# A change to a kernel

A Trainium2 kernel in raw Bass. Each change is traced through the code before it is run; then its result is given, and at the end why.

## The inputs

From the reference program:

~~~python
D_MODEL = 1024
BATCH = 1
SEQ = 256
DEPTH = 2
N_MIXERS = 2
N_LAYERS_A = (DEPTH + 1) // 2
N_LAYERS_B = DEPTH // 2
A_HEADS = 4
A_QK_DIM = D_MODEL // (2 * A_HEADS)
A_V_DIM = D_MODEL // A_HEADS
A_CHUNK = 128
A_HQ = A_HEADS * A_QK_DIM
A_HV = A_HEADS * A_V_DIM
A_IN_COLS = 2 * A_HQ + 2 * A_HV + 2 * A_HEADS
B_HEADS = 8
B_HEAD_DIM = D_MODEL // (2 * B_HEADS)
B_V_DIM = 2 * B_HEAD_DIM
B_ROT_DIM = B_HEAD_DIM // 4
ROPE_THETA = 500000.0
Q_BLOCK = 128
B_IN_COLS = 3 * D_MODEL
N_EXPERTS = 16
N_GROUPS = 4
EXPERTS_PER_GROUP = N_EXPERTS // N_GROUPS
TOP_K = 2
D_EXPERT = 512
MOE_BLOCK = 128
EPS = 1e-6
RW_HEADS = 8
RW_HEAD = 64
RW_DIM = RW_HEADS * RW_HEAD
RW_LORA_W = 64
RW_LORA_A = 64
RW_LORA_G = 128
RW_SPLITS = [RW_DIM, 2 * RW_DIM, 3 * RW_DIM, 3 * RW_DIM + RW_LORA_W,
             3 * RW_DIM + RW_LORA_W + RW_LORA_A]
SG_GROUPS = 4
SG_CHUNK = 128
SG_GROUP_DIM = 128
SG_DIM = SG_GROUPS * SG_GROUP_DIM
AB_IN_DIM = AB_SHIFT_DIM + 2 * SG_DIM
MLA_HEADS = 16
def setup_inputs(seed=0):
    out = dict(first_inputs(seed))
    for name, value in second_inputs(seed + 1).items():
        if name != "x":
            out[name + "_2"] = value
    return out
def setup_inputs(seed=0):
    import zlib
    import numpy as np
    out = dict(_drawn_inputs(seed))
    spreads = {}
    factors = {'a_h_norm': 3.146,
     'b_q_norm': 5.425,
     'b_k_norm': 7.773,
     'b_lam_k1': 2.699,
     'b_lam_k2': 3.351,
     'b_o_norm': 3.678,
     'rw_w2_2': 8.0,
     'rw_a0_2': 2.877,
     'rw_k_k_2': 8.0,
     'rw_k_a_2': 4.887,
     'rw_gn_g_2': 8.0,
     'rw_gn_b_2': 7.707,
     'sg_ln_g_2': 8.0,
     'sg_ln_b_2': 8.0,
     'sg_b_2': 2.749,
     'mla_q_norm_2': 8.0,
     'mla_kv_norm_2': 8.0,
     'moe_b_group_2': 8.0,
     'moe_b_expert_2': 8.0}
    for name, (base, spread) in spreads.items():
        noise = np.random.default_rng([zlib.crc32(name.encode()), seed]).standard_normal(out[name].shape)
        drawn = base * np.exp(spread * noise) if base else spread * noise
        out[name] = jnp.asarray(drawn.astype(out[name].dtype))
    for name, factor in factors.items():
        out[name] = (out[name] * factor).astype(out[name].dtype)
    return out
~~~

## The kernel

This version passes the check below. Parts that the changes do not touch are left out, as marked.

~~~python
from contextlib import ExitStack, contextmanager
import math
import numpy as np
import concourse.bass as bass
from concourse import mybir
F32 = mybir.dt.float32
I32 = mybir.dt.int32
ALU = mybir.AluOpType
ACT = mybir.ActivationFunctionType
AX_X = mybir.AxisListType.X
P = 128
D = 1024
KT = D // P
S = 256
TT = S // P
RING = 6
SLOT = 4096
BUF = 2048
# ... lines 19 to 28 left out
EPS_COL, LN_EPS_COL, GN_EPS_COL, ONE_COL, WARM_COL = 26, 27, 28, 29, 30
CAP = 64
NARROW = 32
FIXED = 2
MAXLEFT = 14
def shape_constants():
# ... lines 35 to 76 left out
    names, at, parts = {}, 0, []
# ... lines 78 to 81 left out
    return names, np.ascontiguousarray(np.concatenate(parts, axis=1))
# ... lines 83 to 107 left out
STAGE_SEMS = [0]
@contextmanager
def stage(nc, tag, names):
    names = names.split()
    first = STAGE_SEM0 if STAGE_SEMS[0] != STAGE_SEM0 else STAGE_SEM_END - len(names)
    STAGE_SEMS[0] = first
    with ExitStack() as held:
        sems = [held.enter_context(nc.semaphore(f"{tag}_{n}", num=first + i)) for i, n in enumerate(names)]
        with nc.Block() as block:
            yield (block, *sems)
        nc.gpsimd.sem_clear(range(first, first + len(names)))
# ... lines 119 to 139 left out
class Chip:
    def __init__(self, nc, t, ctx, cnames):
        self.nc, self.t = nc, t
        def sb(name, shape, dt=F32):
            return ctx.enter_context(nc.sbuf_tensor(name, shape, dt))
        self.ring = sb("ring", [P, RING, SLOT])
        self.X = sb("X", [P, KT, S])
        self.H = sb("H", [P, KT, S])
        self.big = sb("scratch", [P, NBUF * BUF])
        self.B = [self.big[:, i * BUF:(i + 1) * BUF] for i in range(NBUF)]
        self.PS = ctx.enter_context(nc.psum_tensor("PS", [P, 8, BANK], F32))
        self.vec = sb("vec", [P, NVEC])
        self.mod = sb("mod", [P, 96])
        self.small = sb("small", [P, 64])
        self.route = sb("route", [P, 136 + S])
        self.later_in = ctx.enter_context(nc.semaphore("later_in"))
        self.later = 0
        self.left = sb("left", [1, 64], I32)
        self.act_rows = sb("act_rows", [P, 512])
        self.late = sb("late", [P, BUF])
        self.ada_win = self.late[:, 0:KT * 63].rearrange("p (k n) -> p k n", k=KT)
        self.ada_ones = sb("ada_ones", [P, 63])
        self.ident = sb("ident", [P, P])
        self.ones = sb("ones", [P, P])
        self.ones64 = sb("ones64", [P, P])
        self.consts = t["consts"]
        self.cnames = cnames
        self.slot_loaded = [ctx.enter_context(nc.semaphore(f"slot_loaded{i}")) for i in range(RING)]
        self.slot_free = [ctx.enter_context(nc.semaphore(f"slot_free{i}")) for i in range(RING)]
        self.plan = []
        self.used = 0
        self.spare_loaded = [ctx.enter_context(nc.semaphore(f"spare_loaded{i}")) for i in range(3)]
# ... lines 172 to 177 stand in the diff
    def v(self, name, j=0, w=1):
        at, _ = VCOL[name]
        return self.vec[:, at + j:at + j + w]
    def const(self, name):
        at, w = self.cnames[name]
        return self.consts[:, at:at + w]
    def row(self, name, j=0, w=None):
        at, ww = RCOL[name]
        w = ww if w is None else w
        return self.t["rows"][0:1, at + j:at + j + w].to_broadcast([P, w])
    def unit(self, u):
        _, a, b = self.plan[u].shape
        return self.ring[:, u % RING, 0:a * b].rearrange("p (a b) -> p a b", b=b)
    def loaded(self, eng, u):
        eng.wait_ge(self.slot_loaded[u % RING], 16 * (u // RING + 1))
    def freed(self, u):
        return self.slot_free[u % RING]
    def load(self, sp, v):
        if v >= len(self.plan) or v in self.dynamic:
            return
        if v >= RING:
            sp.wait_ge(self.slot_free[v % RING], v // RING)
        sp.dma_start(self.unit(v), self.plan[v]).then_inc(self.slot_loaded[v % RING], 16)
    def spare(self, i):
        x, at = self.spare_plan[self.spare_used][i]
# ... lines 203 to 208 left out
    def catch_up(self, sp, most=RING):
        for v in self.pending[:most]:
            self.load(sp, v)
        self.pending = self.pending[most:]
# ... lines 213 to 215 left out
def w_units(w, widths=None):
    k, n = w.shape
    v = w.rearrange("(k p) n -> p k n", p=P)
    out, at = [], 0
    widths = widths or [min(SLOT // (k // P), n)] * (n // min(SLOT // (k // P), n))
    for b in widths:
        out.append(v[:, :, at:at + b])
        at += b
    assert at == n
    return out
def project(C, tag, tiles, units, evict, on="act", nb=4, loads=(), late={}, late_evict=None,
# ... lines 227 to 233 left out
    with stage(nc, tag, "chain summed evicted late_evicted aside reply landed") as (
# ... lines 235 to 247 left out
        def gone(eng, i):
            if i in late:
                eng.wait_ge(late_evicted, sum(j in late for j in range(i + 1)))
            else:
                eng.wait_ge(evicted, sum(j not in late for j in range(i + 1)))
        @block.tensor
        def _(pe):
            seen = -1
            for i, (u, pairs, M, N) in enumerate(tiles):
                if i in tensor_at:
                    tensor_at[i](pe, aside, reply)
                if u is not None and u > seen:
                    C.loaded(pe, u0 + u)
                    seen = u
                if i >= nb:
                    gone(pe, i - nb)
                if late.get(i) is not None:
                    gone(pe, late[i]) if late[i] >= 0 else pe.wait_ge(aside, -late[i])
# ... lines 266 to 311 left out
def cm_tiles(C, u, x, cols=None, m=P, kt=KT, at=0):
    w = C.unit(C.used + u)
    cols = cols or w.shape[2] - at
    return [(u, [(w[:, k, at + j * m:at + (j + 1) * m], x[:, k, :]) for k in range(kt)], m, S)
            for j in range(cols // m)]
def tm_tiles(C, u, x, kt=KT, cols=slice(None)):
    w = C.unit(C.used + u)
    return [(u, [(x[:, k, tt * P:(tt + 1) * P], w[:, k, cols]) for k in range(kt)], P, w[:, 0, cols].free_size())
            for tt in range(TT)]
def norm(C, tag, src, groups, per, mat, n, eps, sq, out, post=None, affine=None, center=None, floor=None,
         setup=None, loads=(), before=None, ahead=(), router=None, fill=None, fill_mid=None):
# ... lines 323 to 327 left out
    banks = groups // gb
# ... lines 329 to 334 left out
        sums, means = view(0), view(4)
# ... lines 336 to 448 left out
    def __init__(self, outputs, groups, scores=None):
        self.outputs, self.groups, self.scores = outputs, groups, scores
# ... lines 451 to 458 left out
def modulated_norm(C, tag, gain, shift, scale, loads=(), before=None, ahead=(), router=None):
# ... lines 460 to 467 left out
def layer_norm(C, tag, src, g, b, loads=(), before=None, ahead=(), router=None, fill=None, fill_mid=None):
# ... lines 469 to 471 left out
def ada_unit(C, pe, at, u, last_u=23):
# ... lines 473 to 484 left out
        last = C.nc.vector.tensor_scalar(acc, w[:, k, :], c, None, ALU.mult) if k == 0 else \
# ... lines 486 to 491 left out
        last = C.nc.tensor.matmul(C.PS[:, bank, at + j:at + j + 1], fold[:, j * P:(j + 1) * P], C.ones[:, 0:1],
                                  start=True, stop=True)
# ... lines 494 to 498 left out
def begin(C):
    nc, t = C.nc, C.t
    rows = C.B[8][:, 512:1024]
    gain, shift, scale = C.v("norm1", 0, 8), C.mod[:, 0:8], C.mod[:, 8:16]
    a, r, SQ = C.small[:, 0:KT], C.B[1][:, 0:S], tiles3(C.B[0])
    first = [(C.vec[:, :], t["vec"]), (C.ident[:, :], C.const("ident")), (C.ones[:, :], C.const("ones"))]
    later = [(C.ones64[:, :], C.const("ones64"))] + mlstm_loads(C)
    names = "chain small_in x_in cleared silu windowed squared square_sum logged root scaled summed taken turned modulated"
    with stage(nc, "begin", names) as (block, chain, small_in, x_in, cleared, silu, windowed, squared, square_sum, logged,
# ... lines 508 to 524 left out
        def _(act):
            act.wait_ge(small_in, 16 * len(first))
# ... lines 527 to 533 left out
            nc.scalar.activation(r, C.PS[:, 0, 0:S], ACT.Ln, scale=1.0 / D, bias=C.small[:, EPS_COL:EPS_COL + 1]).then_inc(logged, 1)
            act.wait_ge(logged, 1)
            nc.scalar.activation(r, r, ACT.Exp, scale=-0.5).then_inc(root, 1)
            act.wait_ge(summed, 1)
            nc.scalar.copy(rows, C.PS[:, ADA_BANK, :]).then_inc(taken, 1)
# ... lines 539 to 542 left out
        def _(pe):
# ... lines 544 to 553 left out
            pe.wait_ge(taken, 1)
# ... lines 555 to 558 left out
        def _(dve):
# ... lines 560 to 570 left out
            for k in range(KT):
                nc.vector.scalar_tensor_tensor(C.H[:, k, :], C.X[:, k, :], gain[:, k:k + 1], r, ALU.mult, ALU.mult).then_inc(scaled, 1)
# ... lines 573 to 579 left out
            dve.sem_inc(modulated, 1)
            for k in range(1, KT, 2):
                nc.vector.tensor_scalar(C.H[:, k, :], C.H[:, k, :], a[:, k:k + 1], shift[:, k:k + 1], ALU.mult, ALU.add)
    C.used += FIRST
def add_residual(C, gate):
    def evict(dve, i, ps):
        return C.nc.vector.scalar_tensor_tensor(C.X[:, i, :], ps, gate[:, i:i + 1], C.X[:, i, :], ALU.mult, ALU.add)
    return evict
def add_alpha(C, dst):
    def evict(dve, i, ps):
        return C.nc.vector.scalar_tensor_tensor(dst[:, i, :], C.X[:, i, :], ALPHA, ps, ALU.mult, ALU.add)
    return evict
FILL_BANKS = (6, 7)
class Filler:
    def __init__(self, C, tiles, slots, kept):
        self.C, self.tiles, self.slots, self.kept = C, tiles, slots, kept
        self.at = self.slot = self.seen = 0
    def place(self, t):
        return self.C.PS[:, FILL_BANKS[t % 2], 0:S]
    def fill(self, pe, made, taken):
        self.slot += 1
        upto = KT * len(self.tiles) * self.slot // self.slots
        while self.at < upto:
            t, k = divmod(self.at, KT)
            u, pairs, _ = self.tiles[t]
            if k == 0:
                if t == 0 or u != self.tiles[t - 1][0]:
                    self.C.loaded(pe, u)
                if t >= 2:
                    pe.wait_ge(taken, t - 1)
            last = self.C.nc.tensor.matmul(self.place(t), *pairs[k], start=(k == 0), stop=(k == KT - 1))
            if k == KT - 1:
                last.then_inc(made, 1)
            self.at += 1
    def made_in(self, slot):
        return len(self.tiles) * slot // self.slots
    def take(self, dve, made, taken, upto):
        while self.seen < upto:
            t = self.seen
            dve.wait_ge(made, t + 1)
            u, _, dst = self.tiles[t]
            if u != self.kept and (t + 1 == len(self.tiles) or self.tiles[t + 1][0] != u):
# ... lines 622 to 628 stand in the diff
    W = maps * 2 * P
    E = [buf[:, i * W:(i + 1) * W].rearrange("p (m k) -> p m k", m=maps) for i in range(4)]
    at = 4 * W
    PT = [buf[:, at + i * 2 * P:at + (i + 1) * 2 * P].rearrange("p (b q) -> p b q", b=2) for i in range(2)]
    at += 4 * P
# ... lines 634 to 654 stand in the diff
                    h, qb = items[i]
                    if i >= ahead:
                        pe.wait_ge(expd, i - ahead + 1)
# ... lines 658 to 664 stand in the diff
                if 3 <= i < n + 3:
                    j = i - 3
                    pe.wait_ge(probs, j + 1)
                    if j >= 2:
                        pe.wait_ge(probs_T, j - 1)
                    for b in range(nks[j]):
                        last = nc.tensor.transpose(C.PS[:, 2 + j % 2, b * P:(b + 1) * P],
                                                   E[j % 4][:, 0, b * P:(b + 1) * P], C.ident[:, :])
                    last.then_inc(transposed, 1)
                between(i)
                if i >= 4:
                    j = i - 4
                    h, qb = items[j]
                    pe.wait_ge(probs_T, j + 1)
                    if j >= 2:
                        pe.wait_ge(out, j - 1)
                    for x in range(len(values(h, 0))):
                        for b in range(nks[j]):
                            vv, M, col = values(h, b)[x]
                            last = nc.tensor.matmul(C.PS[0:M, 4 + j % 2, col * P:(col + 1) * P], vv,
                                                    PT[j % 2][:, b, :], start=(b == 0), stop=(b == nks[j] - 1))
                    last.then_inc(pv_done, 1)
                between(i)
        @block.vector
        def _(dve):
            mark, need = marker(dve, chain)
            for i in range(n + 2):
                j = i - 2
                if i < n:
                    nk = nks[i]
                    dve.wait_ge(scored, i + 1)
                    if causal:
                        diag = bank(i, (nk - 1) * P, nk * P)
                        masked = mark(nc.vector.tensor_tensor(diag, diag, mask.unsqueeze(1).to_broadcast([P, maps, P]), ALU.add))
                if j >= 0:
                    e, s = E[j % 4], sm[j % 4]
                    w = nks[j] * P
                    dve.wait_ge(expd, j + 1)
                    inverse = mark(nc.vector.reciprocal(s, s))
                if i < n:
                    if causal:
                        need(masked)
                    if i >= 4:
                        dve.wait_ge(expd, i - 3)
                    top = mark(nc.vector.tensor_reduce(mx[i % 4], bank(i, 0, nk * P), AX_X, ALU.max))
                if j >= 0:
                    need(inverse)
                    if maps == 2:
                        second = mark(nc.vector.tensor_scalar(e[:, 1, 0:w], e[:, 1, 0:w], s[:, 1:2], lam, ALU.mult, ALU.mult))
                    else:
                        nc.vector.tensor_scalar(e[:, 0, 0:w], e[:, 0, 0:w], s[:, 0:1], None, ALU.mult).then_inc(probs, 1)
                if i < n:
                    need(top)
                    nc.vector.tensor_scalar(mx[i % 4], mx[i % 4], -scale, None, ALU.mult).then_inc(limit, 1)
                if j >= 0 and maps == 2:
                    need(second)
# ... lines 721 to 727 stand in the diff
            for i in range(n + 4):
                if 3 <= i < n + 3:
                    j = i - 3
                    act.wait_ge(transposed, j + 1)
                    if j >= 2:
                        act.wait_ge(pv_done, j - 1)
                    nc.scalar.copy(PT[j % 2][:, 0:nks[j], :],
                                   C.PS[:, 2 + j % 2, 0:nks[j] * P].rearrange("p (b q) -> p b q", q=P)).then_inc(probs_T, 1)
                if i >= 4:
                    j = i - 4
                    h, qb = items[j]
                    act.wait_ge(pv_done, j + 1)
                    _, M, _ = values(h, 0)[0]
                    parts = len(values(h, 0))
                    nc.scalar.copy(dest(h, qb), C.PS[0:M, 4 + j % 2, 0:parts * P].rearrange(
                        "p (b q) -> p b q", b=parts)).then_inc(out, 1)
                if i < n:
                    act.wait_ge(limit, i + 1)
# ... lines 746 to 752 stand in the diff
class MemoryValues:
    BANKS = (2, 3)
    def __init__(self, C, units, mem):
        self.C, self.units, self.mem = C, units, mem
        self.at = 0
    def keep(self):
        return self.C.ring[:, self.mem % RING, KT * S:].rearrange("p (t v) -> p t v", t=TT)
    def fill(self, pe, n):
        C, M = self.C, self.C.unit(self.mem)
        for self.at in range(self.at, self.at + n):
            t, k = divmod(self.at, KT)
            a, tt = divmod(t, TT)
            if self.at == 0:
                C.loaded(pe, self.mem)
            if k == 0 and tt == 0:
                C.loaded(pe, self.units[a])
            last = C.nc.tensor.matmul(C.PS[:, self.BANKS[tt], :], M[:, k, tt * P:(tt + 1) * P], C.unit(self.units[a])[:, k, :],
                                      start=(k == 0), stop=(k == KT - 1))
            if k == KT - 1:
                last.then_inc(C.values_made, 1)
        self.at += 1
    def take(self, act, t):
        C = self.C
        a, tt = divmod(t, TT)
        act.wait_ge(C.values_made, t + 1)
        C.nc.scalar.copy(self.keep()[:, tt, a * 512:(a + 1) * 512], C.PS[:, self.BANKS[tt], :])
        if tt == TT - 1:
            act.sem_inc(C.freed(self.units[a]), 1)
def tiles3(x, j0=0, n=KT):
    return x[:, j0 * S:(j0 + n) * S].rearrange("p (j t) -> p j t", t=S)
# ... lines 783 to 789 left out
DA_UNITS = "wawawawaww"
DA_OUT_UNITS = "wawaaa"
def mlstm(C):
    nc = C.nc
    Q, K_ = tiles3(C.B[0], 0, 4), tiles3(C.B[0], 4, 4)
    V = C.B[1].rearrange("p (t v) -> p t v", t=TT)
    O = tiles3(C.B[2])
# ... lines 797 to 804 left out
    at = [i for i, x in enumerate(ML_UNITS) if x == "w"]
    tiles = cm_tiles(C, at[0], C.H) + cm_tiles(C, at[1], C.H) + tm_tiles(C, at[2], C.H) + tm_tiles(C, at[3], C.H) \
# ... lines 807 to 822 left out
    def fold(dve, link, evicted, aside, reply, landed):
        for n, at in enumerate(fold_at):
            link(ada_fold(C, dve, link, at, FOLD[n]))
            dve.sem_inc(C.freed(at), 1)
            dve.sem_inc(aside, 1)
# ... lines 828 to 992 left out
    at = [i for i, x in enumerate(order) if x == "w"]
# ... lines 994 to 1016 left out
def diff_attention(C):
    nc = C.nc
    Q, K_ = tiles3(C.B[0]), tiles3(C.B[1])
    V = C.B[2].rearrange("p (t v) -> p t v", t=TT)
    O = tiles3(C.B[3])
    m = C.B[9]
    rot, mask, inv = m[:, 0:P], m[:, P:2 * P], m[:, 256:257]
# ... lines 1024 to 1026 left out
    lam = C.small[:, 16:24]
    at = [i for i, x in enumerate(DA_UNITS) if x == "w"]
    tiles = sum([cm_tiles(C, u, C.H) for u in at[0:4]], []) + tm_tiles(C, at[4], C.H) + tm_tiles(C, at[5], C.H)
# ... lines 1030 to 1036 left out
        a, tt = divmod(i - 16, 2)
# ... lines 1038 to 1042 left out
    def tables(dve, link, aside):
# ... lines 1044 to 1056 left out
        dve.sem_inc(aside, 1)
# ... lines 1058 to 1060 left out
    def sines(act, aside):
# ... lines 1062 to 1065 left out
        nc.scalar.activation(lam[:, 2:4], lam[:, 0:2], ACT.Exp).then_inc(aside, 1)
    R8 = tiles3(C.B[6])
# ... lines 1068 to 1071 left out
    two = lambda b: C.PS[:, b, :].rearrange("p (h t) -> p h t", t=S)
    wide = lambda x: x.unsqueeze(1).to_broadcast([P, 2, S])
    with ExitStack() as held:
        squared, square_sum, logged, root, normed, scaled, turned, roped, folded, added_up = (
            held.enter_context(nc.semaphore(f"da_{n}")) for n in (
# ... lines 1077 to 1079 left out
        def log(act, c):
            act.wait_ge(square_sum, c + 1)
            nc.scalar.activation(chunks[c][3], two(4 + c % 2), ACT.Ln, bias=C.small[:, EPS_COL:EPS_COL + 1],
                                 scale=1.0 / 64).then_inc(logged, 1)
        def inverse_roots(act, cs):
            for c in cs:
                act.wait_ge(logged, c + 1)
                nc.scalar.activation(chunks[c][3], chunks[c][3], ACT.Exp, scale=-0.5).then_inc(root, 1)
# ... lines 1088 to 1118 left out
        def vector_part(dve, link, evicted, aside, reply, landed):
            dve.wait_ge(landed, 16 * len(diff_attention_loads(C)))
            tables(dve, link, aside)
            for n in range(4):
                link(ada_fold(C, dve, link, fold_at[n], HELD[n]))
                dve.sem_inc(C.freed(fold_at[n]), 1)
                dve.sem_inc(folded, 1)
            for cs in (range(4), range(4, 8)):
# ... lines 1127 to 1134 left out
                    nc.vector.tensor_tensor(r, x, wide(cos), ALU.mult).then_inc(scaled, 1)
                for c in cs:
                    x, _, tmp, r = chunks[c]
                    dve.wait_ge(turned, c + 1)
                    link(nc.vector.tensor_tensor(tmp, two(6 + c % 2), wide(sin), ALU.mult))
                    dve.wait_ge(scaled, c + 1)
# ... lines 1141 to 1154 stand in the diff
    def __init__(self, C):
        self.C, self.unit, self.at = C, C.used, 0
        self.mem, self.keys = tiles3(C.late), C.H[:, :, :]
    def product(self, k, j):
        return self.C.unit(self.unit)[:, k, j * P:(j + 1) * P], self.mem[:, k, :]
    def fill(self, pe, n):
        C = self.C
        if self.at == 0:
            C.loaded(pe, self.unit)
        for self.at in range(self.at, self.at + n):
# ... lines 1165 to 1169 left out
    def take(self, eng, copy, j):
        eng.wait_ge(self.C.keys_made, j + 1)
        copy(self.keys[:, j, :], self.C.PS[:, self.BANKS[j], 0:S])
# ... lines 1173 to 1176 left out
def mla(C, early):
# ... lines 1178 to 1181 left out
    V = C.B[4].rearrange("p (t v) -> p t v", t=TT)
    CQ, CKV = tiles3(C.B[5], 0, 2), tiles3(C.B[5], 2, 2)
    kpe = C.B[5][:, 4 * S:5 * S]
    R = tiles3(C.B[5], 5, 2)
    O = tiles3(C.B[6])
    m = C.B[9]
    mask = m[:, P:2 * P]
    cos, sin = m[:, 256:512], m[:, 512:768]
    WQ = C.big[:, 6 * BUF:8 * BUF].rearrange("p (k h c) -> p k h c", k=2, c=P)
    WK = C.B[8][:, 0:1024].rearrange("p (k c) -> p k c", c=P)
    T = C.B[8][:, 1024:2048].rearrange("p (n h t) -> p n h t", n=2, h=2)
# ... lines 1193 to 1195 left out
    tiles = cm_tiles(C, 0, C.X) + [(None, [(WK[:, k, :], C.X[:, k, :]) for k in range(KT)], P, S)]
# ... lines 1197 to 1201 left out
    def weights(dve, link, evicted, aside, reply, landed):
# ... lines 1203 to 1206 left out
        dve.sem_inc(C.freed(u0 + 1), 1)
# ... lines 1208 to 1210 left out
        dve.sem_inc(C.freed(u0 + 2), 1)
# ... lines 1212 to 1218 left out
    def post(link, b):
# ... lines 1220 to 1222 left out
    both = tiles3(C.B[5], 0, 4)
    norm(C, "mla_n", both, 2, 2, C.ones[:, :], 256, EPS_COL, SQ, R, post,
         fill=(lambda pe: early.fill(pe, 8), lambda act: early.take(act, nc.scalar.copy, 2)))
    wkv = C.unit(C.used + 1)
    tiles = [(None, [(WQ[:, k, h, :], CQ[:, k, :]) for k in range(2)], P, S) for h in range(16)]
# ... lines 1228 to 1239 left out
        g, tt = divmod(i - 24, 2)
# ... lines 1241 to 1255 left out
    XK, XV, mem = early.keys, C.B[5].rearrange("p (t v) -> p t v", t=TT), early.mem
    k1, v0 = k0 + 5, k0 + 6
    fill = [(k0, [early.product(k, 3) for k in range(KT)], XK[:, 3, :])]
# ... lines 1259 to 1261 left out
    attention(C, "mla_att", [(h, qb) for h in range(16) for qb in range(TT)], 96 ** -0.5, True, 1,
              lambda h, mm, qb, nk: [(QS[h // 8][0:96, h % 8, qb * P:(qb + 1) * P], KS[h // 8][0:96, h % 8, 0:nk * P])],
              lambda h, kb: [(V[:, kb, h * 64:(h + 1) * 64], 64, 0)],
              (lambda h, qb: O[64 * (h % 2):64 * (h % 2) + 64, h // 2:h // 2 + 1, qb * P:(qb + 1) * P], None),
              C.B[7], mask, fill, (v0, v0 + RING), k1)
    C.used += 2
    T = tiles3(C.B[0])
    project(C, "mla_out", cm_tiles(C, 0, O) + cm_tiles(C, 1, O), 2, add_alpha(C, T), on="dve")
    return T
def cross_attention(C, tag, src, gain, bias, begun=None):
    nc = C.nc
# ... lines 1273 to 1289 stand in the diff
        return nc.scalar.copy(Q[:, i - first_q, :] if i >= first_q else place[i], ps)
    cen, sq, r = tiles3(C.B[6]), tiles3(C.B[7]), C.B[9][:, 0:S]
    means, squares = C.PS[:, 4, 0:S], C.PS[:, 5, 0:S]
    with ExitStack() as held:
        mean_sum, centered, squared, square_sum, logged, root, scaled, normed = (
            held.enter_context(nc.semaphore(f"{tag}_ln_{n}")) for n in (
# ... lines 1296 to 1320 left out
        def act_root(act, aside, evicted):
            act.wait_ge(square_sum, 1)
            nc.scalar.activation(r, squares, ACT.Ln, bias=C.small[:, LN_EPS_COL:LN_EPS_COL + 1], scale=1.0 / D).then_inc(logged, 1)
            act.wait_ge(logged, 1)
            nc.scalar.activation(r, r, ACT.Exp, scale=-0.5).then_inc(root, 1)
# ... lines 1326 to 1329 left out
        def pe_wait(pe, aside, reply):
            pe.wait_ge(normed, KT)
        if made:
            at = dict(tensor_at={0: pe_means, 2: pe_squares, first_q: pe_wait}, scalar_at={0: act_squares, 2: act_root, 3: act_bias})
        else:
# ... lines 1335 to 1341 stand in the diff
    at = {}
    if not made:
        C.pending = list(range(begun.mem + RING, C.used + RING))
        at = dict(vector_at={0: lambda dve, link, aside, reply: dve.sem_inc(C.freed(begun.mem), 1)})
    project(C, tag + "out", cm_tiles(C, 0, O) + cm_tiles(C, 1, O), 2, add_alpha(C, T), on="dve", **at)
    return T
class Moe:
    def __init__(self, C, E):
        self.E, self.cap = E, CAP
        self.wide = 4 if E == 16 else 3
        self.first_wide = E == 16
        self.htok = C.B[6].rearrange("p (t d) -> p t d", t=TT)
        self.yacc = tiles3(C.B[7])
        b = C.big[:, 8 * BUF:10 * BUF]
        self.xg = b[:, 0:1024].rearrange("p (k c) -> p k c", k=KT)
        self.yg = b[:, 1024:2048]
        self.gT = b[:, 2048:2048 + S]
        self.gT_next = b[:, 3840:3840 + S]
        self.pick = b[:, 2304:2560].rearrange("p (t c) -> p t c", t=TT)
        self.sil = b[:, 2560:3072]
        self.actT = b[:, 3072:3584].rearrange("p (f c) -> p f c", f=4)
        self.actT_narrow = b[:, 3072:3328].rearrange("p (f c) -> p f c", f=4)
        self.pick_w = b[:, 3584:3840].rearrange("p (t c) -> p t c", t=TT)
        self.act = C.act_rows[:, :]
        w = E + 2
        self.rank = C.route[:, 0:2 * w].rearrange("p (t e) -> p t e", t=TT)
        self.gate = C.route[:, 2 * w:4 * w].rearrange("p (t e) -> p t e", t=TT)
        self.iota = C.route[:, 136:136 + S]
        self.left = C.left[0:1, 0:32]
        self.order = C.left[0:1, 32:32 + E - FIXED]
        self.list_row = C.H[:, :, :].rearrange("p k t -> p (k t)")[0:1, :]
        self.count = self.list_row[:, 544:544 + E]
        self.slots = self.list_row[:, 760:760 + E]
        self.ow_gu = C.big[:, 0:8192]
        self.ow_down = C.big[:, 8192:12288].rearrange("p (k n) -> p k n", k=4)
class Leftover:
    def __init__(self, C, M):
        h = C.H[:, :, :].rearrange("p k t -> p (k t)")
        self.htok = M.htok
        self.pick = h[:, 0:128].rearrange("p (t c) -> p t c", t=TT)
        self.pick_w = h[:, 128:384].rearrange("p (t c) -> p t c", t=TT)
        self.gT_next = h[:, 384:640]
        self.xg = h[:, 640:1152].rearrange("p (k c) -> p k c", k=KT)
# ... lines 1385 to 1405 left out
def route(C, tag, M, X, hier, ahead, sources):
    nc = C.nc
    E, G = M.E, 4
    per = E // G
# ... lines 1410 to 1415 left out
    def take(n, w=None):
        at = o[0]
        o[0] += TT * n
        return b[:, at:at + TT * n].rearrange("p (t n) -> p t n", t=TT)
# ... lines 1420 to 1432 left out
    place, more, hits, rank_of, number = table(64, n), table(96, E), table(128, n), table(160, 1), table(161, 1)
# ... lines 1434 to 1601 left out
    nc, E = C.nc, M.E
    n = 3 * E
    o1 = lambda i: M.list_row[:, i * 96:i * 96 + n]
    live, before, key, one, first = (o1(i) for i in range(5))
# ... lines 1606 to 1619 left out
        place = M.iota[0:1, part * m + 1:part * m + m + 1].unsqueeze(2).to_broadcast([1, m, n])
# ... lines 1621 to 1627 left out
    for tt in range(TT):
# ... lines 1629 to 1640 left out
def gather(C, M, w, done, rows=None):
# ... lines 1642 to 1644 left out
        for tt in range(TT):
            nc.tensor.matmul(C.PS[:, k // 4, (k % 4) * P:(k % 4) * P + w], M.htok[:, tt, k * P:(k + 1) * P],
                             M.pick[:, tt, 0:w], start=(tt == 0), stop=(tt == 1))
    for tt in range(TT):
        last = nc.tensor.transpose(C.PS[0:rows, 3, tt * P:(tt + 1) * P], M.pick_w[:, tt, 0:rows], C.ident[:, :])
    last.then_inc(done, 1)
def take_gathered(C, M, w, done, rows=None):
# ... lines 1652 to 1656 left out
def row_product(C, x, ws, bank, col=slice(None), ks=None):
# ... lines 1658 to 1668 left out
        for tt in range(TT):
            nc.tensor.matmul(C.PS[:, 0, 64 * k:64 * k + 64], M.htok[:, tt, k * P:(k + 1) * P], M.pick[:, tt, 0:64],
                             start=(tt == 0), stop=(tt == 1))
    for tt in range(TT):
        last = nc.tensor.transpose(C.PS[:, 1, tt * P:(tt + 1) * P], M.pick_w[:, tt, :], C.ident[:, :])
# ... lines 1674 to 1720 left out
        last = nc.tensor.transpose(C.PS[:, bank, f * P:f * P + w], M.act[0:w, f * P:(f + 1) * P], C.ident[0:w, 0:w])
# ... lines 1722 to 1726 left out
        last = nc.tensor.matmul(C.PS[:, bank, j * S:(j + 1) * S], M.yg[0:w, d * P:(d + 1) * P], gT[0:w, :],
                                start=True, stop=True)
# ... lines 1729 to 1735 left out
    E, u0, WIDE = M.E, C.used, M.wide
# ... lines 1737 to 2047 left out
    M = Moe(C, 16)
# ... lines 2049 to 2051 left out
    both = M.ow_gu.rearrange("p (k n) -> p k n", k=KT)
# ... lines 2053 to 2059 left out
def moe2(C, tag, l):
    t = C.t
    M = Moe(C, 32)
# ... lines 2063 to 2068 left out
    T = M.yacc
# ... lines 2070 to 2082 left out
def mixer_ab(C, close):
    nc = C.nc
    B = C.B
# ... lines 2086 to 2099 left out
    tiles = cm_tiles(C, 0, C.X) + tm_tiles(C, 1, C.X) + cm_tiles(C, 2, C.X)
# ... lines 2101 to 2103 left out
    late = {i: -3 for i in range(first_mix, len(tiles))}
# ... lines 2105 to 2136 left out
        both = lambda x: x.unsqueeze(1).to_broadcast([P, TT, 512])
# ... lines 2138 to 2150 left out
    def mixed(link, i, ps):
        g, tt = divmod(i - first_mix, 2)
        c = slice(tt * P, (tt + 1) * P)
        link(nc.vector.tensor_tensor(q3[:, i - first_mix, :], ps, bs[:, g, :], ALU.add))
        return nc.vector.tensor_tensor(MIX[:, 4 + g, c], q3[:, i - first_mix, :], U[:, g, c], ALU.mult)
# ... lines 2156 to 2169 left out
    K2, E = half(B[6], 0), half(B[6], 1)
# ... lines 2171 to 2177 left out
    to_end = PC.unsqueeze(3).to_broadcast([P, 4, S // RC, RC])
    Btok, Ktok = (B[4][:, i * 1024:(i + 1) * 1024].rearrange("p (t c) -> p t c", t=TT) for i in range(2))
    Htok, Vtok = (B[2][:, i * 1024:(i + 1) * 1024].rearrange("p (t c) -> p t c", t=TT) for i in range(2))
    SQ = At
    banks = lambda at: C.PS[:, at:at + 2, :].rearrange("p b (h t) -> p (b h) t", t=S)
# ... lines 2183 to 2189 stand in the diff
        @block.tensor
        def _(pe):
            def low_rank(j0, lhsT, rhs):
                for j in range(4):
                    if j0 + j >= 4:
# ... lines 2195 to 2219 left out
            pe.wait_ge(made, 1)
# ... lines 2221 to 2223 left out
            pe.wait_ge(made, 2)
# ... lines 2225 to 2227 left out
        def _(act):
# ... lines 2229 to 2239 left out
            nc.scalar.activation(RN, RN, ACT.Exp, scale=-0.5).then_inc(root, 1)
            nc.scalar.activation(Bt, CS, ACT.Exp, scale=-1.0).then_inc(expd, 1)
# ... lines 2242 to 2245 left out
            nc.scalar.activation(Rt, CS, ACT.Exp).then_inc(expd, 1)
            nc.scalar.activation(At, LW, ACT.Exp).then_inc(expd, 1)
            act.wait_ge(expd, 3)
# ... lines 2249 to 2309 left out
    def bank(b):
        return C.PS[:, b, :].rearrange("p (h c) -> p h c", c=P)
# ... lines 2312 to 2463 left out
    unit = Hf[:, 0:64]
# ... lines 2465 to 2467 left out
    with stage(nc, "rw_seq", names) as (block, chain, united, diagonal, added_u, made_m, u_taken, m_taken, extra, r_ready, stepped,
# ... lines 2469 to 2544 left out
        def _(pool):
            nc.gpsimd.tensor_tensor(unit, C.ident[:, 0:64], C.ident[:, 64:128], ALU.add).then_inc(united, 1)
# ... lines 2547 to 2576 left out
    def post(link, b):
# ... lines 2578 to 2583 left out
    norm(C, "rw_gn", YT, 4, 1, C.ones64[:, :], 64, GN_EPS_COL, B[7][:, 0:1024], RN, post, center=YI, setup=setup,
         fill=(lambda pe: values.fill(pe, 8), lambda act: values.take(act, 2)))
    T = tiles3(B[0])
    project(C, "ab_out", cm_tiles(C, 0, MIX) + cm_tiles(C, 1, MIX), 2, add_alpha(C, T), on="dve")
    return T, values
def weight_plan(t):
    plan, spare, dynamic = [], [], set()
    def experts_of(parts, n, buffers):
        units = [w for e in range(0, n, 2) for x in parts for w in (x[e], x[e + 1])]
        spare.append(list(zip(units[3:6], buffers)))
        dynamic.update(range(len(plan) + 3, len(plan) + len(units) - 3))
        return units[0:3] + units[6:]
    def mixed(order, w):
        return [next(w if x == "w" else ada) for x in order]
    ada = iter(w_units(t["w_ada"][0]) + w_units(t["w_ada"][1]))
    plan += [next(ada) for _ in range(FIRST)]
    for l in range(2):
# ... lines 2601 to 2607 stand in the diff
        if l == 0:
# ... lines 2609 to 2615 stand in the diff
            plan += xa[0:1] + w_units(w[:, 0:512]) + [w.rearrange("(k p) n -> p k n", p=P)[:, :, 448:544]]
            plan += w_units(t["mla_wq_b_2"]) + w_units(t["mla_wkv_b_2"])
            plan += xa[1:3] + w_units(t["mla_w_out_2"]) + xa[3:4]
        plan += w_units(t["xa_wq_2"][l]) + w_units(t["xa_wo_2"][l])
        plan += experts_of(moe2_rows(t, l), 32, (2, 0, 1))
    return plan, spare, dynamic
def two_blocks(nc, t, cnames, out):
    with ExitStack() as ctx:
        C = Chip(nc, t, ctx, cnames)
        C.plan, C.spare_plan, C.dynamic = weight_plan(t)
# ... lines 2626 to 2634 left out
        for l in range(2):
            gb = lambda n: (C.v(f"ln{n}_g_2", 8 * l, 8), C.v(f"ln{n}_b_2", 8 * l, 8))
            T, begun = (mla(C, early), None) if l else mixer_ab(C, close)
            T = cross_attention(C, f"xa{l}", T, *gb(1), begun)
            memory = [] if l else [(tiles3(C.late), t["mem_T"])]
# ... lines 2640 to 2643 left out
            else:
                early = EarlyKeys(C)
# ... lines 2646 to 2655 left out
def lay_out(x):
    parts = []
# ... lines 2658 to 2705 left out
~~~

## The check

Each version is built for the chip and then run in the instruction-level simulator with its race detector on. The run must end, and the outputs must be finite and agree with the reference within bounds. A version can fail by a data race, a semaphore race, a deadlock, NaN or inf, wrong values, a read of memory that it has not written, or a refusal by the build. The simulator fills memory that was never written with NaN and refuses most reads of bytes that still belong to an earlier tile. The race detector takes semaphore waits and drains, with what follows from them, as order. Queue order serves between TensorE's matmuls and transposes, except in the row-tile case below; on another engine it does not order a compute instruction's write after an earlier compute instruction's read, whatever the distance. It also counts as data races, when nothing orders them, two engines on one PSUM bank and 32-partition quadrant, reads included; two matmuls from different row tiles of one tiling mode into one bank and quadrant; and two Pool instructions in which different Q7 cores both read or both write the same 16 partitions, the cores being counted from each operand's start partition. A wait on an engine's compute instruction covers its earlier compute instructions. Most reads of SBUF or PSUM bytes last written under another tensor's name are refused, padding included.

## Change 1, to the kernel above

~~~diff
--- before.py
+++ after.py
@@ -172,6 +172,7 @@
         self.spare_plan = []
         self.dynamic = set()
         self.values_made = ctx.enter_context(nc.semaphore("values_made"))
+        self.early_made = ctx.enter_context(nc.semaphore("early_made"))
         self.keys_made = ctx.enter_context(nc.semaphore("keys_made"))
         self.pending = []
         self.spare_used = 0
@@ -622,7 +623,7 @@
                 dve.sem_inc(self.C.freed(u), 1)
             self.C.nc.vector.tensor_copy(dst, self.place(t)).then_inc(taken, 1)
             self.seen += 1
-def attention(C, tag, items, scale, causal, maps, scores, values, combine, buf, mask, fill=(), fill_loads=(), kept=None):
+def attention(C, tag, items, scale, causal, maps, scores, values, combine, buf, mask, fill=(), fill_loads=(), kept=None, fill_from=0, memory=None):
     nc = C.nc
     dest, lam = combine
     n = len(items)
@@ -634,21 +635,25 @@
     mx = [buf[:, at + 2 * i:at + 2 * i + maps] for i in range(4)]
     sm = [buf[:, at + 8 + 2 * i:at + 8 + 2 * i + maps] for i in range(4)]
     nks = [(qb + 1 if causal else TT) for _, qb in items]
-    first = ((0, 1) if fill else (0, 1, 6, 7), (0, 6))[maps - 1]
+    first = (0, 1) if fill else (0, 1, 6, 7)
     ahead = len(first)
-    bank = lambda i, w0, w1: C.PS[:, first[i % ahead]:first[i % ahead] + maps, w0:w1]
-    filler = Filler(C, fill, 3 * n, kept)
-    with stage(nc, tag, "chain scored limit expd probs transposed probs_T pv_done out fill_made fill_taken") as (
-            block, chain, scored, limit, expd, probs, transposed, probs_T, pv_done, out, fill_made, fill_taken):
+    bank = lambda i, w0, w1: C.PS[:, first[i % ahead], 0:maps * S].rearrange("p (m k) -> p m k", m=maps)[:, :, w0:w1]
+    filler = Filler(C, fill, 3 * (n - fill_from), kept)
+    with stage(nc, tag, "chain scored limit expd probs transposed probs_T pv_done out fill_made fill_taken memory_in") as (
+            block, chain, scored, limit, expd, probs, transposed, probs_T, pv_done, out, fill_made, fill_taken, memory_in):
         if fill:
             @block.sync
             def _(sp):
+                if memory is not None:
+                    sp.dma_start(memory, C.t["mem_T"]).then_inc(memory_in, 16)
                 for v in fill_loads:
                     C.load(sp, v)
         @block.tensor
         def _(pe):
             def between(i):
-                if fill and i < n:
+                if fill and fill_from <= i < n:
+                    if memory is not None and filler.at == 0:
+                        pe.wait_ge(memory_in, 16)
                     filler.fill(pe, fill_made, fill_taken)
             for i in range(n + 4):
                 if i < n:
@@ -658,7 +663,7 @@
                     for m in range(maps):
                         pairs = scores(h, m, qb, nks[i])
                         for k, (lhsT, rhs) in enumerate(pairs):
-                            last = nc.tensor.matmul(C.PS[:, first[i % ahead] + m, 0:nks[i] * P], lhsT, rhs,
+                            last = nc.tensor.matmul(bank(i, 0, nks[i] * P)[:, m, :], lhsT, rhs,
                                                     start=(k == 0), stop=(k == len(pairs) - 1))
                     last.then_inc(scored, 1)
                 between(i)
@@ -721,7 +726,7 @@
                     nc.vector.scalar_tensor_tensor(e[:, 0, 0:w], e[:, 0, 0:w], s[:, 0:1], e[:, 1, 0:w],
                                                    ALU.mult, ALU.subtract).then_inc(probs, 1)
                 if fill and i < n:
-                    filler.take(dve, fill_made, fill_taken, filler.made_in(3 * (i - 1)))
+                    filler.take(dve, fill_made, fill_taken, filler.made_in(3 * max(0, i - 1 - fill_from)))
             filler.take(dve, fill_made, fill_taken, len(fill))
         @block.scalar
         def _(act):
@@ -746,7 +751,7 @@
                     if i >= 4:
                         act.wait_ge(transposed, i - 3)
                     for m in range(maps):
-                        last = nc.scalar.activation(E[i % 4][:, m, 0:nks[i] * P], C.PS[:, first[i % ahead] + m, 0:nks[i] * P],
+                        last = nc.scalar.activation(E[i % 4][:, m, 0:nks[i] * P], bank(i, 0, nks[i] * P)[:, m, :],
                                                     ACT.Exp, bias=mx[i % 4][:, m:m + 1], scale=scale,
                                                     accum_out=sm[i % 4][:, m:m + 1])
                     last.then_inc(expd, 1)
@@ -1141,14 +1146,28 @@
                     nc.vector.tensor_tensor(x, r, tmp, ALU.add).then_inc(roped, 1)
         project(C, "da_in", tiles, len(DA_UNITS), evict, nb=3, loads=diff_attention_loads(C), vector=vector_part, scalar_at={i: scalar_part(i) for i in range(2, 18)},
                 tensor_at={i: tensor_part(i) for i in range(3, 20)})
+    x0, mem, early = C.used, C.H[:, :, :], tiles3(C.late, 0, 4)
+    product = lambda k, j: (C.unit(x0)[:, k, j * P:(j + 1) * P], mem[:, k, :])
+    fill = [(x0, [product(k, j) for k in range(KT)], early[:, j, :]) for j in range(3)]
     attention(C, "da_att", [(h, qb) for h in range(8) for qb in range(TT)], 64 ** -0.5, True, 2,
               lambda h, mm, qb, nk: [(Q[64 * mm:64 * mm + 64, h, qb * P:(qb + 1) * P], K_[64 * mm:64 * mm + 64, h, 0:nk * P])],
               lambda h, kb: [(V[:, kb, h * P:(h + 1) * P], P, 0)],
-              (lambda h, qb: O[:, h:h + 1, qb * P:(qb + 1) * P], lam[:, 4:5]), C.big[:, 5 * BUF:7 * BUF], mask)
+              (lambda h, qb: O[:, h:h + 1, qb * P:(qb + 1) * P], lam[:, 4:5]), C.big[:, 5 * BUF:7 * BUF], mask,
+              fill, kept=x0, fill_from=3, memory=mem)
+    C.pending = [x0 + RING]
+    def last_key(pe):
+        for k in range(KT):
+            last = nc.tensor.matmul(C.PS[:, FILL_BANKS[0], 0:S], *product(k, 3), start=(k == 0), stop=(k == KT - 1))
+        last.then_inc(C.early_made, 1)
+    def take_key(act):
+        act.wait_ge(C.early_made, 1)
+        act.sem_inc(C.freed(x0), 1)
+        nc.scalar.copy(early[:, 3, :], C.PS[:, FILL_BANKS[0], 0:S])
     def post(link, b):
         o = O[:, 2 * b:2 * b + 2, :]
         nc.vector.scalar_tensor_tensor(o, o, C.small[:, 24:25], R8[:, 2 * b:2 * b + 2, :], ALU.mult, ALU.mult)
-    norm(C, "da_on", O, 8, 1, C.ones[:, :], P, EPS_COL, C.B[4], R8, post)
+    norm(C, "da_on", O, 8, 1, C.ones[:, :], P, EPS_COL, C.B[4], R8, post, fill=(last_key, take_key))
+    C.used += 1
     out_with_folds(C, "da_out", DA_OUT_UNITS, O, C.mod[:, 64:72], 20, C.B[0])
 class EarlyKeys:
     BANKS = (5, 6, 5)
@@ -1273,17 +1292,18 @@
     Q, O = tiles3(C.B[1]), tiles3(C.B[4])
     made = begun is None
     if made:
-        M, K_, V = tiles3(C.late), C.H[:, :, :], C.B[5].rearrange("p (t v) -> p t v", t=TT)
+        M, K_, V = tiles3(C.late), [C.H[:, j, :] for j in range(KT)], C.B[5].rearrange("p (t v) -> p t v", t=TT)
         units = 3
         tiles = cm_tiles(C, -4, M)[2:4] + tm_tiles(C, 0, M)
-        place = [K_[:, 6 + j, :] for j in range(2)] + [V[:, tt, 512:1024] for tt in range(TT)]
+        place = K_[6:8] + [V[:, tt, 512:1024] for tt in range(TT)]
         refills = [C.used + 2] + list(range(C.used + RING, C.used + RING + units))
     else:
-        M, K_, V = C.unit(begun.mem), tiles3(C.B[2]), begun.keep()
-        units = 7
-        tiles = tm_tiles(C, 1, M)[1:] + cm_tiles(C, 2, M) + cm_tiles(C, 4, M)
-        place = [V[:, 1, 512:1024]] + [K_[:, j, :] for j in range(KT)]
-        refills = range(C.used + RING, C.used + RING + 3)
+        M, V = C.unit(begun.mem), begun.keep()
+        K_ = [tiles3(b, 0, 4)[:, j, :] for b in (C.late, C.B[2]) for j in range(4)]
+        units = 6
+        tiles = tm_tiles(C, 1, M)[1:] + cm_tiles(C, 3, M)
+        place = [V[:, 1, 512:1024]] + K_[4:8]
+        refills = range(C.used + RING, C.used + RING + 2)
     first_q = len(tiles)
     tiles += cm_tiles(C, units - 2, C.X) + cm_tiles(C, units - 1, C.X)
     def evict(act, i, ps):
@@ -1335,7 +1355,7 @@
             at = dict(tensor_at={1: pe_means, 3: pe_squares, first_q: pe_wait}, scalar_at={1: act_squares, 3: act_root, 5: act_bias})
         project(C, tag + "in", tiles, units, evict, vector=dve_norm, refills=refills, **at)
     attention(C, tag + "att", [(h, qb) for h in range(4) for qb in range(TT)], 256 ** -0.5, False, 1,
-              lambda h, mm, qb, nk: [(Q[:, 2 * h + k, qb * P:(qb + 1) * P], K_[:, 2 * h + k, :]) for k in range(2)],
+              lambda h, mm, qb, nk: [(Q[:, 2 * h + k, qb * P:(qb + 1) * P], K_[2 * h + k]) for k in range(2)],
               lambda h, kb: [(V[:, kb, h * 256 + x * P:h * 256 + (x + 1) * P], P, x) for x in range(2)],
               (lambda h, qb: O[:, 2 * h:2 * h + 2, qb * P:(qb + 1) * P], None), C.B[6], None)
     T = tiles3(C.B[0])
@@ -2183,7 +2203,7 @@
     bank_sums, bank_bonus = banks(4), banks(0)
     bank_rank = lambda j: C.PS[:, (0, 1, 6, 7)[j], 0:S]
     turned_at = (6, 6, 4)
-    values = MemoryValues(C, (C.used + 2, C.used + 3), C.used + 5)
+    values = MemoryValues(C, (C.used + 2, C.used + 3), C.used + 4)
     names = "chain scaled_k squared square_sum floored logged root unit_k summed evicted bonus_in bonus expd made turned v_taken"
     with stage(nc, "rw_prep", names) as (block, chain, scaled_k, squared, square_sum, floored, logged, root, unit_k, summed, evicted,
                                          bonus_in, bonus, expd, made, turned, v_taken):
@@ -2601,7 +2621,7 @@
         if l == 0:
             plan += mixed(ML_UNITS, iter(w_units(t["a_w_in"][:, 0:3072]))) + mixed(ML_OUT_UNITS, iter(w_units(t["a_w_out"])))
         else:
-            plan += mixed(DA_UNITS, iter(w_units(t["b_w_in"]))) + mixed(DA_OUT_UNITS, iter(w_units(t["b_w_out"])))
+            plan += mixed(DA_UNITS, iter(w_units(t["b_w_in"]))) + w_units(t["xa_wkv_2"][0])[0:1] + mixed(DA_OUT_UNITS, iter(w_units(t["b_w_out"])))
         gu, dn = moe1_rows(t, l)
         plan += experts_of((gu[:, :, 0:4, :], gu[:, :, 4:8, :], dn), 16, (1, 2, 0))
     for l in range(2):
@@ -2609,7 +2629,7 @@
             w = w_units(t["ab_w_in_2"], [512, 512, 512, 256, 512, 512])
             xa = w_units(t["xa_wkv_2"][0])
             plan += w[4:6] + w[3:4] + w[0:3] + w_units(t["ab_w_out_2"])
-            plan += xa[2:4] + xa[0:1] + [t["mem_T"]] + xa[1:2]
+            plan += xa[2:4] + [t["mem_T"]] + xa[1:2]
         else:
             w = t["mla_w_in_2"]
             xa = w_units(t["xa_wkv_2"][1])
~~~

### Trace

1. The diff in order.
   - Chip: new semaphore `early_made`.
   - `attention`: new arguments `fill_from` and `memory`. `first` becomes (0, 1) with a fill, else (0, 1, 6, 7), for either `maps`. `bank` now packs the maps side by side in one bank. The filler gets 3 * (n - fill_from) slots. New stage semaphore `memory_in`, and a DMA of `mem_T` into `memory`.
   - Score matmul and Exp now address `bank(i, ...)[:, m, :]`. The DVE take count is shifted by `fill_from`.
   - `diff_attention`: three key tiles are filled into `C.late` from unit x0 and `C.H`. The fourth goes through `norm`'s fill, with `C.pending = [x0 + RING]` and `C.used += 1`.
   - `cross_attention`: `K_` becomes a list, halves in `C.late` and `C.B[2]`. Units go 7 to 6, refills 3 to 2.
   - `MemoryValues` takes mem at used + 4. The plan moves `xa_wkv_2[0]` unit 0 earlier.

2. Plan order. In the AB block the units after `ab_w_out_2` were xa2, xa3, xa0, mem, xa1, wq, wq. They are now xa2, xa3, mem, xa1, wq, wq. With offsets 0, 1, 2, 3, 4, 5, `tm_tiles(C, 1, M)` is xa3, `cm_tiles(C, 3, M)` is xa1, and `units - 2`, `units - 1` are 4 and 5. Mem was used + 5 in the mixer and becomes used + 4. The indices agree.

3. Filler counts. For `da_att` n = 16 and fill_from = 3, so slots = 39 and three tiles give 24 matmuls. First trip i = 3, slot 1: 24*1//39 = 0 matmuls. Slot 2: 1 matmul, after `pe.wait_ge(memory_in, 16)`. Last trip i = 15, slot 39: 24. The wait is asked while `filler.at == 0`, which holds at slots 1 and 2, so it precedes the first product.
   Does DVE wait for a tile too early? At i it asks `made_in(3 * (i - 4))`. At i = 10 that is 3*18//39 = 1 tile, whose last matmul is within slot 18, in PE trip i = 8. PE trip 8 needs only `expd` for item 6, plus probabilities and outputs of still earlier items, none of which depends on this take. Tile 2 waits `taken` 1, which that take gives. No cycle shows.

4. Release of x0. `u != self.kept` stops the filler from freeing it. `take_key` waits `early_made` 1 and then increments `freed(x0)`, after tile 3's last matmul, which follows all earlier matmuls. The copy after it reads PSUM only. Bank 6 inside `norm` depends on lines left out.

5. Shapes in the packed bank. With maps = 2, `C.PS[:, b, 0:512]` viewed as (m k) gives map 0 columns 0..255 and map 1 columns 256..511, 2 KiB in all: one bank. For nks = 1, `bank(i, 0, 128)[:, 1, :]` is columns 256..383. With maps = 1 the view is columns 0..255 as before. The mask add takes [P, 2, 128], in range.

6. Does the second map's `start=True` destroy the first map's scores? Each map's score list has one pair, so map 0 is complete when map 1 starts. The Trainium skill's PSUM page says that a first matmul clears written bits over the bank, not data. The values survive in that respect.

7. Which array rows do those two matmuls use? The scores lambda gives
   `Q[64 * mm:64 * mm + 64, h, qb * P:(qb + 1) * P], K_[64 * mm:64 * mm + 64, h, 0:nk * P]`.
   Map 0 has K = 64 rows from partition 0, and map 1 has 64 rows from partition 64. The TensorE page takes the row tile from the operands' start partition, so these are row tiles 0 and 64 of one tiling mode. Each has M = 128 and writes all four quadrants.
   Before the change the output was `C.PS[:, first[i % ahead] + m, ...]` with first = (0, 6): map 0 in bank 0 or 6, map 1 in bank 1 or 7. The row tiles never shared a bank.
   Now item 0 sends map 0 to bank 0 columns 0..127 and map 1 to bank 0 columns 256..383. Item 1 sends both to bank 1, item 8 both to bank 0, and item 15 both to bank 1, columns 0..255 and 256..511.

8. Does anything order the two? Inside `for m in range(maps):` there is no wait and no increment between the matmuls. Only `last.then_inc(scored, 1)` follows the second, and `pe.wait_ge(expd, i - ahead + 1)` stands before both. Queue order does not serve across row tiles of one tiling mode. The PSUM page states that two TensorE writes from different row tiles of one tiling mode into one bank and quadrant collide, even though each is issued in order, and software must keep them apart. Disjoint columns do not help, as the conflict is by bank and quadrant. This meets the race definition at item 0.

9. Other new accesses, briefly. `mem_T` lands in `C.H` after the `da_in` stage has closed, and its readers wait on `memory_in`. `C.late` columns 0..1023 now hold keys across `da_out` and the later blocks; `C.ada_win` names columns 0..503 of the same buffer, and whether later ada work uses it lies in lines left out. The xa attention calls have K = 128 and maps = 1, so they do not meet the row-tile question. `mla_att` uses rows 0..95 for every item and one map per bank.

10. Weighing. The possible overlap with `ada_win` would come later and is unseen. The row-tile conflict occurs on every schedule, at the first item of `da_att`, with both writes printed and no wait between them. The forecast is a data race on PSUM bank 0 between the two maps' score matmuls.

Verdict before the run: it fails with a data race (chance of passing: 5 in 100).

### Result

The version failed with a data race.

~~~text
PsumBankConflict: PSUM bank conflict (core 0): PE WRITE(PS) and the earlier PE WRITE(PS) both use PSUM bank 0, partitions 0-31, and nothing orders them: the earlier instruction is PE instruction #1349 and engine PE is only synchronized with PE instructions through #1348. PSUM collision: two Tensor Engine matmuls from different row tiles (stationary operands at SBUF partitions 0 and 64, tiling mode 64x128) write the same PSUM bank quadrant (partitions 0-127 and 0-127) without ordering. The PE array runs different row tiles of one tiling mode concurrently; on trn2 this is NRT error 1004 (PSUM_COLLISION) at 4 or more fp32 columns per matmul and silently wrong sums at 1-2 columns.
Prior Instruction I-4299 :  PE Matmult out=[dt.float32@PS_set:[[4096, 128], [1, 128]]] in=[dt.float32@scratch_set+2048:[[20480, 64], [1, 128]], dt.float32@scratch_set:[[20480, 64], [1, 128]]] start_tensor_calc=True stop_tensor_calc=True tile_size=(64, 128) tile_position=(0, 0) 
Current Instruction I-4300 :  PE Matmult out=[dt.float32@PS_set+256:[[4096, 128], [1, 128]]] in=[dt.float32@scratch_set+1312768:[[20480, 64], [1, 128]], dt.float32@scratch_set+1310720:[[20480, 64], [1, 128]]] start_tensor_calc=True stop_tensor_calc=True tile_size=(64, 128) tile_position=(64, 0)  update:S[da_att_scored]++1
~~~

## Trying a fix

Steps 7 and 8 found it: I-4299 and I-4300 are item 0's two map matmuls, operands at partitions 0 and 64, outputs at PS columns 0 and 256 of bank 0. PE instruction #1349 is the unordered earlier one. Waiting on map 0's completion keeps the packed banks and the fill.

~~~diff
--- before.py
+++ after.py
@@ -640,6 +640,6 @@
     bank = lambda i, w0, w1: C.PS[:, first[i % ahead], 0:maps * S].rearrange("p (m k) -> p m k", m=maps)[:, :, w0:w1]
     filler = Filler(C, fill, 3 * (n - fill_from), kept)
-    with stage(nc, tag, "chain scored limit expd probs transposed probs_T pv_done out fill_made fill_taken memory_in") as (
-            block, chain, scored, limit, expd, probs, transposed, probs_T, pv_done, out, fill_made, fill_taken, memory_in):
+    with stage(nc, tag, "chain scored limit expd probs transposed probs_T pv_done out fill_made fill_taken memory_in packed") as (
+            block, chain, scored, limit, expd, probs, transposed, probs_T, pv_done, out, fill_made, fill_taken, memory_in, packed):
         if fill:
             @block.sync
@@ -666,4 +666,7 @@
                             last = nc.tensor.matmul(bank(i, 0, nks[i] * P)[:, m, :], lhsT, rhs,
                                                     start=(k == 0), stop=(k == len(pairs) - 1))
+                        if m + 1 < maps:
+                            last.then_inc(packed, 1)
+                            pe.wait_ge(packed, i + 1)
                     last.then_inc(scored, 1)
                 between(i)
~~~

Map 0 of item i raises packed to i + 1, and map 1 starts only after that, so the row tiles cannot meet in one bank. Items two apart are held by expd. No cycle arises, since map 0 needs nothing later. The stage grows to 13 semaphores, fewer than rw_prep's 16. Bank 6 in the norm fill and C.late's later use rest on left-out lines, which keeps some risk. Chance of passing: 77 in 100.

The patched version passed the check.

The run confirms that map 1's wait on `packed` orders the row tiles and that the check finds no second fault; the patched version was not run on a chip. The patch cures the fault and keeps the packed banks and the fill. It gives up the overlap of the two maps' score matmuls. The other printed attention calls have one map, so nothing more needs mending.

## Why change 1 failed

The rule comes from the PSUM page of the Trainium skill: two TensorE writes from different row tiles of one tiling mode may not use one PSUM bank and quadrant unordered. Before the change, a bank for each map protected these lines, with no wait needed.

A chip would be harmed: the page measured error 1004 at 4 or more fp32 columns per matmul, and these matmuls write at least 128.

The trace in hindsight. The forecast was right. Steps 7 and 8 decided it.

Step 8 says `pe.wait_ge(expd, i - ahead + 1)` "stands before both". It is under `if i >= ahead`, so items 0 and 1, the failing item included, have no such wait. The finding is unaffected.

Step 6 says that map 0 "is complete when map 1 starts". That holds only for its accumulation group, which is one matmul. In time nothing made map 1 wait for map 0 before the patch, as step 8 shows.

Step 3 says tile 2's `taken` 1 is what "that take gives", meaning trip 10. The take at i = 9 already gives it: 3 * 15 // 39 = 1. Step 3 also puts the last matmul of the first tile in PE trip 8; it falls in slot 13, since 24 * 13 // 39 = 8, and that is trip 7. Neither slip brings in a cycle.

Steps 4 and 9 left doubts resting on left-out lines: bank 6 inside `norm`, and `C.ada_win` over `C.late`. The patched version keeps the fourth key's fill in bank 6 and the keys in `C.late`, and it passed, so the check finds a fault in neither.

To carry over. When a change packs several matmul outputs into one PSUM bank and quadrant, check the start partitions of their operands. Different row tiles of one tiling mode, such as halves at partitions 0 and 64, need a wait that covers the earlier matmul's completion or an explicit drain between them, or separate banks or quadrants; neither issue order nor disjoint columns keeps them apart.
